# A change to a kernel

A Trainium2 kernel in raw Bass. Each change is traced through the code before it is run; then its result is given, and at the end why.

## The inputs

From the reference program:

~~~python
D_MODEL = 1024
BATCH = 1
SEQ = 256
DEPTH = 1
D_MIX = D_MODEL
ATTN_WIDTH = D_MIX // 2
CONV_WIDTH = D_MIX - ATTN_WIDTH
N_HEADS = 8
HEAD_DIM = ATTN_WIDTH // N_HEADS
CONV_KERNEL = 31
MOBA_BLOCK = 256
MOBA_TOPK = 3
Q_CHUNK = 64
ROPE_THETA = 10000.0
D_FF = -(-8 * D_MODEL // (3 * 256)) * 256
EPS = 1e-6
D_IN = 3 * ATTN_WIDTH + 2 * CONV_WIDTH
DEPTH_2 = 2
CHUNK = 64
Q_BLOCK = 128
N_MIXERS = 2
N_HEADS_2 = 16
HEAD_DIM_2 = 64
D_ATT = N_HEADS_2 * HEAD_DIM_2
SSM_GROUP = 16
D_SSM = D_MODEL
N_GROUPS = D_SSM // SSM_GROUP
STATE = 64
_FF_RAW = -(-8 * D_MODEL // 3)
D_FF_2 = -(-_FF_RAW // 256) * 256
N_FOX = (DEPTH_2 + 1) // 2
N_S5 = DEPTH_2 // 2
DT_MIN = 1e-3
DT_MAX = 1e-1
_drawn_inputs = setup_inputs
def setup_inputs(seed=0):
    out = dict(first_inputs(seed))
    for name, value in second_inputs(seed + 1).items():
        if name != "x":
            out[name + "_2"] = value
    return out
def setup_inputs(seed=0):
    import zlib
    import numpy as np
    out = dict(_drawn_inputs(seed))
    spreads = {}
    factors = {'norm1_g': 3.243,
     'glu_b': 3.31,
     'q_norm_g': 8.0,
     'k_norm_g': 8.0,
     'conv_ln_g': 3.288,
     'conv_ln_b': 3.356,
     'norm2_g': 2.704,
     'fox_q_gain_2': 4.9,
     'fox_k_gain_2': 4.862,
     's5_lam_re_2': 200.0,
     'mix_post_gain_2': 12.055,
     'ffn_pre_gain_2': 7.476,
     'ffn_post_gain_2': 42.208,
     's5_log_dt_2': 54.784,
     's5_lam_im_2': 50.032,
     's5_b_re_2': 64.0,
     's5_b_im_2': 64.0,
     's5_c_re_2': 64.0,
     's5_c_im_2': 64.0}
    for name, (base, spread) in spreads.items():
        noise = np.random.default_rng([zlib.crc32(name.encode()), seed]).standard_normal(out[name].shape)
        drawn = base * np.exp(spread * noise) if base else spread * noise
        out[name] = jnp.asarray(drawn.astype(out[name].dtype))
    for name, factor in factors.items():
        out[name] = (out[name] * factor).astype(out[name].dtype)
    return out
~~~

## The kernel

This version passes the check below. Parts that the changes do not touch are left out, as marked.

~~~python
import math
from contextlib import ExitStack
import numpy as np
import concourse.bass as bass
from concourse import mybir
F32 = mybir.dt.float32
F32R = mybir.dt.float32r
BF16 = mybir.dt.bfloat16
ACT = mybir.ActivationFunctionType
ALU = mybir.AluOpType
AX = mybir.AxisListType
P = 128
TOK = 256
RT = TOK // P
D = 1024
KT = D // P
# ... lines 17 to 20 left out
HD = 64
H1 = 8
# ... lines 23 to 28 stand in the diff
NCH = TOK // T
GB = 4
# ... lines 31 to 35 left out
class Program:
    def __init__(self, nc, ctx, io):
        self.nc, self.ctx, self.io = nc, ctx, io
# ... lines 39 to 71 left out
    def sem(self, name):
        shared, _ = self.resolve(name)
        if shared not in self.sems:
            self.sems[shared] = self.ctx.enter_context(self.nc.semaphore(shared))
        return self.sems[shared]
    def past(self, name, value):
        return self.sem(name), self.resolve(name)[1] + value
    def plan_units(self):
        io = self.io
# ... lines 81 to 104 left out
        w_in = io["w_in"][0]
# ... lines 106 to 120 left out
        ffn("f3", io["ffn_w_gate_2"][1], io["ffn_w_up_2"][1], io["ffn_w_down_2"][1])
    def place(self):
# ... lines 123 to 129 stand in the diff
            nonlocal cur
            t = at(name, shape, dt, cur)
            self.where[name] = cur
            cur += (int(np.prod(shape[1:])) * (2 if dt == BF16 else 4) + 31) // 32 * 32
            return t
        self.where = {}
        self.x = fixed("x_res", [P, RT, D], F32)
        self.nat = fixed("nat", [P, RT, D], F32)
        self.actH = fixed("actH", [P, KT, TOK], F32R)
        self.actL = fixed("actL", [P, KT, TOK], F32R)
# ... lines 140 to 143 left out
        self.ident = fixed("ident", [P, P], F32)
        self.ones = fixed("ones", [P, P], F32)
        self.tri = fixed("tri", [P, P], F32)
# ... lines 147 to 154 stand in the diff
        self.ss = fixed("ss", [P, 16], F32)
        self.rs = fixed("rs", [P, 16], F32)
# ... lines 157 to 159 left out
        self.qkg = fixed("qkg", [P, 4, HD], F32)
        self.nmax, self.rsum, self.rinv = (fixed(n, [P, RT, H2], F32) for n in ("nmax", "rsum", "rinv"))
# ... lines 162 to 172 left out
        work_bytes = 2 * 2048 + 2304 + 2 * 2304 + 2 * 2048 + 2 * 4096
        W0 = end - end % 32 - work_bytes
# ... lines 175 to 181 stand in the diff
        self.rtb = pen("rtb", [P, 2, GB, T, SC])
        self.ob = pen("ob", [P, 2, GB, T + 1, SC])
        self.otmp = pen("otmp", [P, GB, T + 1, SC])
# ... lines 185 to 200 stand in the diff
        self.cacc = pen("cacc", [P, 4, TOK])
        self.csig = pen("csig", [P, 4, TOK])
        self.qn, self.kn = pen("qn", [P, RT, AW]), pen("kn", [P, RT, AW])
        self.vn = pen("vn", [P, RT, AW])
        self.qt, self.kt1 = pen("qt1", [HD, H1, TOK]), pen("kt1", [HD, H1, TOK])
# ... lines 206 to 217 stand in the diff
        pen = Pen(R0, P0)
# ... lines 219 to 221 left out
        pen = Pen(R0)
# ... lines 223 to 233 left out
        pen = Pen(R0)
# ... lines 235 to 252 left out
        self.ps = ctx.enter_context(nc.psum_tensor("ps", [P, 8, 512], F32))
# ... lines 254 to 267 left out
    def split_high(self, act, n0, it=0):
        n = n0 + 4 * it
        act.wait_ge(self.landed[n0 % RAW], 16 * (n0 // RAW + 1) + 16 * it)
        if n0 >= RING:
            act.wait_ge(self.used, n - RING + 1)
        act.activation(self.whi[:, n0 % RING, :], self.wraw[:, n0 % RAW, :], ACT.Copy).then_inc(self.hi_done, 1)
    def split_low(self, dve, n0, it=0):
        n = n0 + 4 * it
        dve.wait_ge(self.hi_done, n + 1)
        dve.tensor_tensor(self.wlo[:, n0 % RING, :], self.wraw[:, n0 % RAW, :],
                          self.whi[:, n0 % RING, :].bitcast(F32), ALU.subtract).then_inc(self.lo_done, 1)
# ... lines 279 to 292 left out
    def mm_quarter(self, pe, n0, banks, half, k, ready=None):
# ... lines 294 to 308 left out
    def mm_half_k(self, pe, n0, banks, half, ready=None):
        for k in range(4):
            self.mm_quarter(pe, n0, banks, half, k, ready)
    def mm_k_pair(self, pe, n0, base, xh, xl, k0, kn, waits=()):
# ... lines 313 to 332 left out
    def pe_turn(self, pe, st, banks, n=KT, natural_ready=None):
        tp = self.sem(st + "_transposed")
        for kt in range(n):
            if kt >= len(banks):
                pe.wait_ge(*self.past(st + "_act_ready", kt - len(banks) + 1))
            for r in range(RT):
                if kt == 0:
                    pe.wait_ge(*self.past(st + "_nat_ready", r + 1))
                last = pe.transpose(self.tp_spot(kt, banks)[:, r * P:(r + 1) * P],
                                    self.nat[:, r, kt * P:(kt + 1) * P], self.ident[:])
            last.then_inc(tp, 1)
    def act_turn(self, act, st, banks, n=KT, gain=None):
        for kt in range(n):
            act.wait_ge(*self.past(st + "_transposed", kt + 1))
            g = 1.0 if gain is None else self.vec[:, gain + kt:gain + kt + 1]
            act.activation(self.actH[:, kt, :], self.tp_spot(kt, banks), ACT.Copy, scale=g)\
               .then_inc(self.sem(st + "_high_ready"), 1)
    def dve_turn(self, dve, st, banks, n=KT, gain=None):
        for kt in range(n):
            dve.wait_ge(*self.past(st + "_high_ready", kt + 1))
            hi = self.actH[:, kt, :].bitcast(F32)
            if gain is None:
                i = dve.tensor_tensor(self.actL[:, kt, :], self.tp_spot(kt, banks), hi, ALU.subtract)
            else:
                i = dve.scalar_tensor_tensor(self.actL[:, kt, :], self.tp_spot(kt, banks),
                                             self.vec[:, gain + kt:gain + kt + 1], hi, ALU.mult, ALU.subtract)
            i.then_inc(self.sem(st + "_act_ready"), 1)
    def act_squares(self, act, st, src, ready=None, values=None):
# ... lines 361 to 365 left out
    def pool_rstd(self, pool, st, n, mean_of, ready, value):
        pool.wait_ge(*self.past(ready, value))
        pool.tensor_scalar(self.rs[:, 0:n], self.ss[:, 0:n], 1.0 / mean_of, EPS, ALU.mult, ALU.add)\
            .then_inc(self.sem(st + "_var"), 1)
        pool.wait_ge(*self.past(st + "_var", 1))
        pool.tensor_tensor(self.rs[:, 0:n], self.rs[:, 0:n], self.mhalf[:, 0:n], ALU.pow)\
            .then_inc(self.sem(st + "_rstd"), 1)
# ... lines 373 to 393 left out
    def pe_pair(self, pe, st, n0, a, f0, it=0, f_step=0, ready=None):
# ... lines 395 to 401 left out
    def act_pair(self, act, st, n0, a, f0, it=0, f_step=0):
# ... lines 403 to 413 left out
    def dve_pair(self, dve, st, n0, a, f0, it=0, f_step=0):
# ... lines 415 to 428 left out
    def over_pairs(self, eng, one, prep=None):
# ... lines 430 to 437 left out
    def pe_ffn(self, pe, st, a, prep=False):
        n = self.first[st + ".up"]
        act_ready = st + "_act_ready"
        self.over_pairs(pe, lambda dn, f0, it, fs: self.pe_pair(
            pe, st, n + dn, a, f0, it, fs, act_ready if dn == 0 else None),
            (lambda b0, it, bs: self.pe_prep(pe, a, b0, it, bs)) if prep else None)
        n = self.first[st + ".down"]
        base = self.ffn_banks(a)[2]
        for i in range(FT // 2):
            if i == 0:
                pe.wait_ge(*self.past(act_ready, KT))
            pe.wait_ge(*self.past(st + "_glow", i + 1))
            self.mm_k_pair(pe, n + i, base, self.gH, self.gL, 2 * i, FT)
            if prep and i % 2 == 1:
                self.pe_prep(pe, a, FP + i // 2)
    def act_ffn(self, act, st, a, prep=False):
        n = self.first[st + ".up"]
        self.over_pairs(act, lambda dn, f0, it, fs: self.act_pair(act, st, n + dn, a, f0, it, fs),
                        (lambda b0, it, bs: self.act_prep(act, a, b0, it, bs)) if prep else None)
        n = self.first[st + ".down"]
        for i in range(FT // 2):
            if n + i + 2 < len(self.units) and i < FT // 2 - 1:
                self.split_high(act, n + i + 2)
            if prep and i % 2 == 1:
                self.act_prep(act, a, FP + i // 2)
    def dve_ffn(self, dve, st, a):
        n = self.first[st + ".up"]
        self.over_pairs(dve, lambda dn, f0, it, fs: self.dve_pair(dve, st, n + dn, a, f0, it, fs))
        n = self.first[st + ".down"]
        for i in range(FT // 2 - 1):
            if n + i + 2 < len(self.units):
                self.split_low(dve, n + i + 2)
# ... lines 470 to 527 left out
    def pe_attention(self, pe, st, heads, qt, kt, v, p, pt, sb, tb, o_at, between=None):
# ... lines 529 to 578 left out
    def dve_attention(self, dve, st, heads, pt, nmax, sb, tb, between=None):
# ... lines 580 to 595 left out
    def pe_heads(self, pe, st, src, heads, ready, value, banks, first_fill):
        pe.wait_ge(*self.past(ready, value))
        w = src.shape[-1]
        for f in range((heads[1] - heads[0]) // 2):
# ... lines 600 to 602 left out
            for i in range(2):
                for r in range(RT):
                    c = (2 * i + r) * P
                    last = pe.transpose(self.ps[0:w, banks[n % 2], c:c + P], src[:, r, heads[0] + 2 * f + i, :],
# ... lines 607 to 616 left out
class Chain:
    def __init__(self, eng, sem):
        self.eng, self.sem, self.n = eng, sem, 0
    def step(self, ins):
        ins.then_inc(self.sem, 1)
        self.n += 1
        return self.n
    def wait(self, n=None):
        self.eng.wait_ge(self.sem, self.n if n is None else n)
# ... lines 626 to 635 left out
        c.step(pool.affine_select(out=t, in_=t, compare_op=op, fill=fill, base=base,
                                  pattern=[[step, t.shape[-1]]], channel_multiplier=mult))
# ... lines 638 to 657 left out
def powers(c, pool, tr, ti, base, tmp1, tmp2, count):
# ... lines 659 to 662 left out
    c.wait()
# ... lines 664 to 673 left out
PI_C = float(np.float32(TWO_PI - PI_A - PI_B))
# ... lines 675 to 681 stand in the diff
    c.step(tt(s["th"], s["LI"], s["dt"], ALU.mult))
    c.wait()
# ... lines 684 to 687 left out
    for i, part in enumerate((PI_A, PI_B, PI_C)):
        c(ts(s["t"], s["k"], part, None, ALU.mult))
        c(tt(s["thr"], s["th"] if i == 0 else s["thr"], s["t"], ALU.subtract))
    ts(s["thr"], s["thr"], 3.1415925, -3.1415925, ALU.min, ALU.max).then_inc(m.sem("angle"), 1)
    c.step(tt(s["den"], s["LR"], s["LR"], ALU.mult))
    c.step(tt(s["m1"], s["LI"], s["LI"], ALU.mult))
    c.wait()
    tt(s["den"], s["den"], s["m1"], ALU.add).then_inc(m.sem("den"), 1)
# ... lines 696 to 708 left out
    c.wait()
# ... lines 710 to 712 left out
    c.wait()
    c(tt(s["nre"], s["nre"], s["sh"], ALU.subtract))
    for out, (a, b), (d, e), op in (("zr", ("nre", "LR"), ("ai", "LI"), ALU.add),
# ... lines 716 to 718 left out
        c(tt(s[out], s[out], s["t"], op))
# ... lines 720 to 734 stand in the diff
    for out, top, sign_t, bottom, sign_b, ks in (
# ... lines 736 to 739 left out
    c.wait()
# ... lines 741 to 763 left out
N1, N2, MIXPRE, FFNPRE, GLUB, DWB, LNG, LNB = 0, 8, 16, 32, 48, 56, 60, 64
# ... lines 765 to 767 left out
def build(nc, io, out):
    with ExitStack() as ctx:
        m = Program(nc, ctx, io)
        sem, ps, first = m.sem, m.ps, m.first
        nmax, rsum, rinv = m.nmax, m.rsum, m.rinv
# ... lines 773 to 803 left out
        @block.gpsimd
# ... lines 805 to 811 stand in the diff
                for r in range(RT):
                    g = m.qkg[:, i, :]
                    c.step(pool.tensor_tensor(m.ropeg[:, i, r, 0, :], m.rope[:, r, 0, :], g, ALU.mult))
                    for h in range(2):
                        a, b = slice(32 * h, 32 * h + 32), slice(32 - 32 * h, 64 - 32 * h)
                        last = pool.tensor_tensor(m.ropeg[:, i, r, 1, a], m.rope[:, r, 1, a], m.qkg[:, i, b],
                                                  ALU.mult)
                        if (i, r, h) == (1, RT - 1, 1):
                            last.then_inc(sem("rope_ready"), 1)
# ... lines 821 to 832 stand in the diff
                    m.pool_prep(pool, 1 + j, it, 2)
# ... lines 834 to 866 left out
        @block.tensor
# ... lines 868 to 894 stand in the diff
            m.pe_heads(pe, "a1", m.kn[:].rearrange("p r (h d) -> p r h d", d=HD), (0, H1), "k_ready", 2, (2, 3),
# ... lines 896 to 925 stand in the diff
            for r in range(RT):
                for k in range(KT):
# ... lines 928 to 931 left out
                    last = pe.matmul(o, xl, m.wfH[:, k, :], start=False, stop=(k == KT - 1))
            last.then_inc(sem("f_done"), 1)
# ... lines 934 to 987 left out
            for q in range(16):
                last = pe.transpose(ps[:, 4 + q // 4, (q % 4) * P:(q % 4 + 1) * P],
# ... lines 990 to 995 left out
            for j in range(4):
                for q in range(16):
                    last = pe.matmul(ps[:, j, q * NCH:(q + 1) * NCH], m.RTab[:, 16 * j + q, :], m.Uall[:, q, j, :],
# ... lines 999 to 1012 left out
            for q in range(16):
                for j in range(4):
                    o = ps[32 * j:32 * j + 32, 4 + q // 4, (q % 4) * P:(q % 4 + 1) * P]
                    pe.matmul(o, m.Uall[:, q, j, :], m.TTab[:, 16 * j + q, :], start=True, stop=False)
                    last = pe.matmul(o, m.X33[:, 16 * j + q, 0:NCH], m.OTab[:, 16 * j + q, :], start=False, stop=True)
                if q % 4 == 3:
                    last.then_inc(sem("y_done"), 1)
# ... lines 1020 to 1025 left out
            m.pe_turn(pe, "f3", (0, 1, 2, 3))
            m.pe_ffn(pe, "f3", 4)
# ... lines 1028 to 1070 stand in the diff
            m.split_high(act, 4)
            for j in range(4):
                act.wait_ge(m.used, first["u"] + 3 + j // 2)
# ... lines 1074 to 1085 stand in the diff
            act.activation(s5["sh"], s5["thr"], ACT.Sin, scale=0.5).then_inc(f5, 1)
            act.activation(s5["tt"], s5["lrc"], ACT.Tanh, scale=0.5).then_inc(f5, 1)
            act.wait_ge(*m.past("abs_angle", 1))
            act.activation(m.cosT[:], s5["ab"], ACT.Sin, scale=-1.0, bias=m.halfpi[:]).then_inc(f5, 1)
            act.activation(s5["eb"], s5["lrb"], ACT.Exp).then_inc(f5, 1)
            m.split_high(act, 6)
            m.split_high(act, 7)
            def head_squares(st, banks, unit, sq):
                act.wait_ge(m.used, unit)
                for r in range(RT):
                    act.activation(sq[:, r, :], ps[:, banks[r], :], ACT.Square).then_inc(sem(st + "_sq"), 1)
# ... lines 1097 to 1102 stand in the diff
            m.split_high(act, 10)
            m.split_high(act, 11)
            for r in range(RT):
                act.wait_ge(m.used, first["v"] + 2)
# ... lines 1107 to 1119 stand in the diff
                act.activation(m.csq[:, j, :], m.cacc[:, j, :], ACT.Silu, scale=m.vec[:, LNG + j:LNG + j + 1],
# ... lines 1121 to 1131 stand in the diff
               .then_inc(sem("wf_in"), 16)
            act.dma_start(m.fb[:], io["fox_b_f_2"].to_broadcast([P, H2])).then_inc(sem("fb_in"), 16)
            act.dma_start(m.gb[0][:], io["mix_post_gain_2"][0:1, :].to_broadcast([P, D])).then_inc(sem("gain0_in"), 16)
            act.dma_start(m.gb[1][:], io["ffn_post_gain_2"][0:1, :].to_broadcast([P, D])).then_inc(sem("gain1_in"), 16)
            m.act_squares(act, "fp", lambda r: m.x[:, r, :], "fp_x_ready", (1, 2))
            act.wait_ge(*m.past("wf_in", 16))
            act.activation(m.wfH[:], m.wf[:], ACT.Copy).then_inc(sem("wf_high"), 1)
# ... lines 1139 to 1141 left out
            act.activation(m.fl[:, 2], m.fl[:, 1], ACT.Exp, scale=-1.0).then_inc(sem("f_exp"), 1)
# ... lines 1143 to 1188 left out
            act.dma_start(m.gb[0][:], io["mix_post_gain_2"][1:2, :].to_broadcast([P, D])).then_inc(sem("gain0_in"), 16)
# ... lines 1190 to 1198 left out
            act.dma_start(m.dsk[:], io["s5_d_2"].to_broadcast([P, D])).then_inc(sem("d_in"), 16)
# ... lines 1200 to 1252 left out
            act.dma_start(m.gb[1][:], io["ffn_post_gain_2"][1:2, :].to_broadcast([P, D])).then_inc(sem("gain1_in"), 16)
# ... lines 1254 to 1277 left out
        def _(dve):
            c = Chain(dve, sem("dve_chain"))
# ... lines 1280 to 1286 stand in the diff
            for j in range(4):
                dve.wait_ge(*m.past("sig", j + 1))
                dve.scalar_tensor_tensor(m.hpad[:, j, TAPS - 1:], ps[:, j // 2, (j % 2) * TOK:(j % 2 + 1) * TOK],
                                         m.vec[:, GLUB + j:GLUB + j + 1], m.csig[:, j, :], ALU.add, ALU.mult)\
                   .then_inc(sem("glu"), 1)
            m.split_low(dve, 5)
            dve.wait_ge(*m.past("angle", 1))
            dve.scalar_tensor_tensor(s5["ab"], s5["thr"], -1.0, s5["thr"], ALU.mult, ALU.max)\
               .then_inc(sem("abs_angle"), 1)
            dve.wait_ge(*m.past("s5_functions", 3))
            c(dve.tensor_scalar(s5["r2"], s5["tt"], -1.0, 1.0, ALU.mult, ALU.add))
# ... lines 1298 to 1304 stand in the diff
                    k, j = taps_left.pop(0)
                    w = m.taps[:, 4 * k + j:4 * k + j + 1]
# ... lines 1307 to 1324 stand in the diff
                for r in range(RT):
                    rs = m.rs[:, 8 * r:8 * r + 8].unsqueeze(2).to_broadcast([P, 8, HD])
# ... lines 1327 to 1330 left out
                    for a in range(2):
                        s_ = m.ropeg[:, ki, r, 1:2, 32 * a:32 * a + 32].to_broadcast([P, 8, 32])
                        c.step(dve.tensor_tensor(hd(m.rtmp2[:])[:, :, 32 * a:32 * a + 32], halves[:, :, 1 - a, :], s_,
# ... lines 1334 to 1354 stand in the diff
                dve.tensor_tensor(m.nat[:, r, 0:AW].rearrange("p (h d) -> p h d", d=HD),
# ... lines 1356 to 1396 stand in the diff
            m.dve_turn(dve, "fp", (0, 1, 2, 3), gain=MIXPRE)
# ... lines 1398 to 1524 left out
            for r in range(RT):
                dve.wait_ge(*m.past(f"y_in{r}", 16))
                dve.wait_ge(*m.past("du", r + 1))
                dve.tensor_tensor(m.nat[:, r, :], m.nat[:, r, :], m.ud[:, r, :], ALU.add).then_inc(sem("y_sum"), 1)
# ... lines 1529 to 1542 left out
            m.dve_turn(dve, "f3", (0, 1, 2, 3), gain=FFNPRE + 8)
# ... lines 1544 to 1566 stand in the diff
    build(nc, io, out)
    r = run_bass_kernel_spmd(nc, [{f"in_{n}": a for n, a in arrays.items()}], core_ids=[0])
    return r.results[0]["out"]
~~~

## The check

Each version is built for the chip and then run in the instruction-level simulator with its race detector on. The run must end, and the outputs must be finite and agree with the reference within bounds. A version can fail by a data race, a semaphore race, a deadlock, NaN or inf, wrong values, a read of memory that it has not written, or a refusal by the build. The simulator fills memory that was never written with NaN and refuses most reads of bytes that still belong to an earlier tile.

## Change 1, to the kernel above

~~~diff
--- before.py
+++ after.py
@@ -23,6 +23,8 @@
 H2 = 16
 AW = H1 * HD
 TAPS = 31
+TAPG = 8
+VCOLS = 72
 NG = 64
 SC = 16
 T = 8
@@ -123,7 +125,6 @@
         nc, ctx = self.nc, self.ctx
         end = nc.sbuf_usable_end
         cur = (nc.sbuf_base + 63) // 64 * 64
-        self.region_end = end
         def at(name, shape, dt, offset):
             return nc.alloc_sbuf_tensor_at(name, shape, dt, offset=offset)
         def fixed(name, shape, dt):
@@ -147,8 +148,8 @@
         self.swap = fixed("swap", [P, P], F32)
         self.identb = fixed("identb", [P, P], BF16)
         self.maskb = fixed("maskb", [P, P], BF16)
-        self.vec = fixed("vec", [P, 68], F32)
-        self.taps = fixed("taps", [P, TAPS * 4], F32)
+        self.vectors = fixed("vectors", [P, VCOLS + TAPS * 4], F32)
+        self.vec, self.taps = self.vectors[:, 0:VCOLS], self.vectors[:, VCOLS:]
         self.mhalf = fixed("mhalf", [P, 16], F32)
         self.halfpi = fixed("halfpi", [P, 1], F32)
         self.zero1 = fixed("zero1", [P, 1], F32)
@@ -175,7 +176,8 @@
         P0 = W0 - prep_bytes
         pen = Pen(P0, W0)
         self.BB1, self.BB2 = pen("BB1", [P, NG, SC]), pen("BB2", [P, NG, SC])
-        self.C1, self.C2 = pen("C1", [P, NG, SC]), pen("C2", [P, NG, SC])
+        self.C12 = pen("C12", [P, 2, NG, SC])
+        self.C1, self.C2 = self.C12[:, 0], self.C12[:, 1]
         self.F1, self.F2 = pen("F1", [P, NG, T + 1]), pen("F2", [P, NG, T + 1])
         self.G1, self.G2 = pen("G1", [P, NG, T]), pen("G2", [P, NG, T])
         pen = Pen(W0)
@@ -185,16 +187,16 @@
         self.rsb = pen("rsb", [P, 2, GB, P])
         self.ksb = pen("ksb", [SC, 2, GB, 2 * P])
         pen = Pen(W0)
-        self.Bre, self.Bim = pen("Bre", [P, NG, SC]), pen("Bim", [P, NG, SC])
-        self.cnat = pen("cnat", [P, 2, 8, 2, HD])
+        self.Bri = pen("Bri", [P, 2, NG, SC])
         self.btmp = pen("btmp", [P, NG, SC])
-        self.BASELEFT = pen.cur
         pen = Pen(W0)
         self.AR, self.AI = pen("AR", [P, NG, T + 1]), pen("AI", [P, NG, T + 1])
         self.atmp, self.atmp2 = pen("atmp", [P, NG, 4]), pen("atmp2", [P, NG, 4])
         pen = Pen(self.where["postgain0"], self.where["postgain0"] + 8192)
-        self.small = {n: pen("s5_" + n, [P, NG]) for n in
-                      ("LR LI ldt dt lr th k t thr ab sh tt lrc lrb eb r1 r2 den rden em ar ai nre zr zi "
+        self.lamdt = pen("s5_lamdt", [P, 3, NG])
+        self.small = {n: self.lamdt[:, i] for i, n in enumerate(("LR", "LI", "ldt"))}
+        self.small |= {n: pen("s5_" + n, [P, NG]) for n in
+                      ("dt lr th k t thr ab sh tt lrc lrb eb r1 r2 den rden em ar ai nre zr zi "
                        "m1").split()}
         pen = Pen(R0, P0)
         self.hpad = pen("hpad", [P, 4, TAPS - 1 + TOK])
@@ -206,12 +208,11 @@
         self.p1 = pen("p1", [P, 2, 384])
         self.pt1 = pen("pt1", [P, 2, 384])
         self.ropeg = pen("ropeg", [P, 2, RT, 2, HD])
+        self.ctmp = pen("ctmp", [P, TOK])
+        self.dtaps = at("dtaps", [P, 2 * TAPG, P], F32, self.where["nat"])
         self.sq1 = at("sq1", [P, RT, AW], F32, self.where["csig"])
         self.csq = at("csq", [P, 4, TOK], F32, self.where["csig"])
         self.rope = at("rope", [P, RT, 2, HD], F32, self.where["pt1"] + 2048)
-        self.vrows = at("vrows", [68, P], F32, self.where["actH"])
-        self.taprows = at("taprows", [TAPS * 4, P], F32, self.where["actH"] + 512)
-        self.lamnat = at("lamnat", [NG, 2, 2, NG], F32, self.where["actH"] + 1024)
         self.diag = at("diag", [P, 2 * P], F32, self.where["p1"])
         self.rtmp = at("rtmp", [P, AW], F32, self.where["p1"])
         self.rtmp2 = at("rtmp2", [P, AW], F32, self.where["pt1"])
@@ -675,7 +676,7 @@
 ROUND = 12582912.0
 def pool_s5_scalars(m, c, pool):
     s = {k: v[:] for k, v in m.small.items()}
-    pool.wait_ge(*m.past("lam_out", 1))
+    pool.wait_ge(*m.past("lamdt_in", 16))
     pool.wait_ge(*m.past("dt", 1))
     tt, ts = pool.tensor_tensor, pool.tensor_scalar
     c.step(tt(s["lr"], s["LR"], s["dt"], ALU.mult))
@@ -720,15 +721,14 @@
         c(tt(s[out], s[out], s["rden"], ALU.mult))
 def pool_s5_inputs(m, c, pool):
     s = m.small
-    pool.wait_ge(*m.past("b_in", 64))
+    pool.wait_ge(*m.past("b_in", 16))
     z = [s[n][:].unsqueeze(2).to_broadcast([P, NG, SC]) for n in ("zr", "zi")]
-    cmul2 = ((m.BB1, m.Bre, z[0], m.Bim, z[1], ALU.subtract), (m.BB2, m.Bim, z[0], m.Bre, z[1], ALU.add))
-    for out, a, za, b, zb, op in cmul2:
-        c.step(pool.tensor_tensor(out[:], a[:], za, ALU.mult))
-        c(pool.tensor_tensor(m.btmp[:], b[:], zb, ALU.mult))
+    re, im = m.Bri[:, 0], m.Bri[:, 1]
+    for out, a, b, op in ((m.BB1, re, im, ALU.subtract), (m.BB2, im, re, ALU.add)):
+        c.step(pool.tensor_tensor(out[:], a, z[0], ALU.mult))
+        c(pool.tensor_tensor(m.btmp[:], b, z[1], ALU.mult))
         c(pool.tensor_tensor(out[:], out[:], m.btmp[:], op))
 def pool_s5_powers(m, c, pool):
-    pool.wait_ge(*m.past("c_out", 4))
     powers(c, pool, m.AR, m.AI, (m.small["ar"][:], m.small["ai"][:]), m.atmp, m.atmp2, T + 1)
     up, dn = slice(0, 64), slice(64, 128)
     rev = slice(T - 1, None, -1)
@@ -805,7 +805,7 @@
         def _(pool):
             c = pool_constants(m, pool)
             m.pool_rstd(pool, "n1", 2, D, "n1_squares", 2)
-            pool.wait_ge(*m.past("qk_in", 16 * 6))
+            pool.wait_ge(*m.past("qk_in", 16 * 2))
             for i in (0, 2):
                 c(pool.tensor_scalar(m.qkg[:, i, :], m.qkg[:, i, :], HD ** -0.5, None, ALU.mult))
             for i in range(2):
@@ -821,12 +821,30 @@
                         else:
                             c.step(last)
             pool_s5_scalars(m, c, pool)
+            pool.wait_ge(*m.past("vectors_in", 16))
+            pool.wait_ge(*m.past("glu", 3))
+            def conv(k0, k1):
+                acc = m.cacc[:, 2, :]
+                for k in range(k0, k1):
+                    w = m.taps[:, 4 * k + 2:4 * k + 3].to_broadcast([P, TOK])
+                    src, out = m.hpad[:, 2, k:k + TOK], acc if k == 0 else m.ctmp[:]
+                    c(pool.tensor_tensor(out, src, w, ALU.mult))
+                    if k == 0:
+                        c(pool.tensor_tensor(acc, acc, m.vec[:, DWB + 2:DWB + 3].to_broadcast([P, TOK]), ALU.add))
+                    elif k < TAPS - 1:
+                        c(pool.tensor_tensor(acc, acc, m.ctmp[:], ALU.add))
+                    else:
+                        pool.tensor_tensor(acc, acc, m.ctmp[:], ALU.add).then_inc(sem("conv_pool"), 1)
+            conv(0, 6)
             m.pool_rstd(pool, "q", 16, HD, "q_head_sums", 1)
+            conv(6, 14)
+            m.pool_rstd(pool, "k", 16, HD, "k_head_sums", 1)
+            conv(14, TAPS)
             pool_s5_inputs(m, c, pool)
-            m.pool_rstd(pool, "k", 16, HD, "k_head_sums", 1)
             m.pool_rstd(pool, "ln", 2, AW, "ln_head_sums", 1)
             pool_s5_powers(m, c, pool)
             m.pool_rstd(pool, "f1", 2, D, "f1_squares", 2)
+            pool.wait_ge(*m.past("c_in", 16))
             m.pool_prep(pool, 0)
             with pool.Fori(0, (FP - 1) // 2) as it:
                 for j in range(2):
@@ -868,27 +886,12 @@
         def _(pe):
             idn = m.ident
             pe.wait_ge(*m.past("consts", 1))
-            pe.wait_ge(*m.past("rows_in", 16 * 13))
-            for i in range(2):
-                pe.transpose(ps[:, 0, 64 * i:64 * i + 64], m.lamnat[:, i, :, :].rearrange("g a p -> g (a p)"),
-                             idn[0:NG, 0:NG])
-            pe.transpose(ps[:, 0, 128:196], m.vrows[:], idn[0:68, 0:68])
-            pe.transpose(ps[:, 0, 256:256 + 4 * TAPS], m.taprows[:], idn[0:4 * TAPS, 0:4 * TAPS])\
-              .then_inc(sem("rows_turned"), 1)
             m.pe_turn(pe, "n1", (4, 5, 6, 7))
             for i in range(4):
-                if i == 0:
-                    pe.wait_ge(*m.past("vec_out", 1))
                 m.mm_features(pe, first["u"] + i, i, ready="n1_act_ready" if i == 0 else None)
-            pe.wait_ge(*m.past("c_in", 64))
-            for i in range(2):
-                for t in range(8):
-                    last = pe.transpose(ps[:, 4 + 2 * i + t // 4, (t % 4) * P:(t % 4 + 1) * P],
-                                        m.cnat[:, i, t, :, :].rearrange("g a p -> g (a p)"), idn[:])
-            last.then_inc(sem("c_turned"), 1)
-            for name, banks, wait in (("q", (4, 5), ("c_out", 2)), ("k", (6, 7), ("c_out", 4)),
-                                      ("v", (0, 1), ("glu", 4))):
-                pe.wait_ge(*m.past(wait[0], wait[1]))
+            for name, banks in (("q", (4, 5)), ("k", (6, 7)), ("v", (0, 1))):
+                if name == "v":
+                    pe.wait_ge(*m.past("glu", 4))
                 for h in range(2):
                     m.mm_half_k(pe, first[name] + h, banks, h)
             m.pe_heads(pe, "a1", m.qn[:].rearrange("p r (h d) -> p r h d", d=HD), (0, H1), "q_ready", 2, (2, 3), 0)
@@ -896,30 +899,43 @@
                        H1 // 2)
             pe.wait_ge(*m.past("a1_heads_out", H1))
             pe.wait_ge(*m.past("v_out", 2))
+            def conv_and_norm(i):
+                h, part = divmod(i, 3)
+                if h < 4:
+                    for k in range(TAPG * h + 3 * part, min(TAPG * h + 3 * part + 3, TAPG * h + TAPG, TAPS)):
+                        if k % TAPG == 0:
+                            pe.wait_ge(*m.past("dtaps_ready", h + 1))
+                        last = pe.matmul(ps[:, 2, 0:TOK], m.dtaps[:, k % (2 * TAPG), :], m.hpad[:, 3, k:k + TOK],
+                                         start=(k == 0), stop=(k == TAPS - 1))
+                    if part == 2:
+                        last.then_inc(sem("conv_tensor"), 1)
+                elif (h, part) == (5, 0):
+                    pe.wait_ge(*m.past("conv_done", 1))
+                    pe.wait_ge(*m.past("conv_pool", 1))
+                    for j in range(4):
+                        last = pe.matmul(ps[:, 3, 0:TOK], m.ones[:], m.cacc[:, j, :], start=(j == 0), stop=(j == 3))
+                    last.then_inc(sem("ln_sum"), 1)
+                elif (h, part) == (7, 0):
+                    pe.wait_ge(*m.past("ln_sq", 1))
+                    for r in range(RT):
+                        for j in range(4):
+                            last = pe.matmul(ps[:, 3, r:r + 1], m.csq[:, j, r * P:(r + 1) * P], m.ones[:, 0:1],
+                                             start=(j == 0), stop=(j == 3))
+                    last.then_inc(sem("ln_second"), 1)
             m.pe_attention(pe, "a1", (0, H1), m.qt, m.kt1, m.vn, m.p1, m.pt1, (4, 5), (6, 7),
-                           lambda r, h: ps[:, r, h * HD:(h + 1) * HD])
-            m.pe_turn(pe, "ao", (6, 7), n=4)
-            pe.wait_ge(*m.past("conv_done", 1))
-            for j in range(4):
-                last = pe.matmul(ps[:, 4, 0:TOK], m.ones[:], m.cacc[:, j, :], start=(j == 0), stop=(j == 3))
-            last.then_inc(sem("ln_sum"), 1)
+                           lambda r, h: ps[:, r, h * HD:(h + 1) * HD], conv_and_norm)
+            m.pe_turn(pe, "ao", (0, 1, 2), n=4)
+            pe.wait_ge(*m.past("ln_diag", 2))
+            pe.matmul(ps[:, 3, 0:TOK], m.ones[:], m.diag[:], start=True, stop=True).then_inc(sem("ln_spread"), 1)
             n = first["o1"]
             ao = (("ao_act_ready", 1),)
-            m.mm_k_pair(pe, n, 0, m.actH, m.actL, 0, KT, ao)
-            pe.wait_ge(*m.past("ln_sq", 1))
-            for r in range(RT):
-                for j in range(4):
-                    last = pe.matmul(ps[:, 5, r:r + 1], m.csq[:, j, r * P:(r + 1) * P], m.ones[:, 0:1],
-                                     start=(j == 0), stop=(j == 3))
-            last.then_inc(sem("ln_second"), 1)
-            m.mm_k_pair(pe, n + 1, 0, m.actH, m.actL, 2, KT, (("ao_act_ready", 3),))
-            pe.wait_ge(*m.past("ln_diag", 2))
-            pe.matmul(ps[:, 4, 0:TOK], m.ones[:], m.diag[:], start=True, stop=True).then_inc(sem("ln_spread"), 1)
+            m.mm_k_pair(pe, n, 4, m.actH, m.actL, 0, KT, ao)
+            m.mm_k_pair(pe, n + 1, 4, m.actH, m.actL, 2, KT, (("ao_act_ready", 3),))
             pe.wait_ge(*m.past("cv_act_ready", 1))
-            m.mm_k_pair(pe, n + 2, 0, m.actH, m.actL, 4, KT)
-            m.mm_k_pair(pe, n + 3, 0, m.actH, m.actL, 6, KT)
-            m.pe_turn(pe, "f1", (4, 5, 6, 7))
-            m.pe_ffn(pe, "f1", 0, prep=True)
+            m.mm_k_pair(pe, n + 2, 4, m.actH, m.actL, 4, KT)
+            m.mm_k_pair(pe, n + 3, 4, m.actH, m.actL, 6, KT)
+            m.pe_turn(pe, "f1", (0, 1, 2, 3))
+            m.pe_ffn(pe, "f1", 4, prep=True)
             m.pe_turn(pe, "fp", (0, 1, 2, 3))
             pe.wait_ge(*m.past("fp_act_ready", KT))
             pe.wait_ge(*m.past("wf_split", 2))
@@ -1028,43 +1044,22 @@
         @block.scalar
         def _(act):
             s5 = {k: v[:] for k, v in m.small.items()}
-            rows = sem("rows_in")
-            for i, lam in enumerate((io["s5_lam_re_2"][0], io["s5_lam_im_2"][0])):
-                for a in range(2):
-                    act.dma_start(m.lamnat[:, i, a, :], lam).then_inc(rows, 16)
-            for at, v in ((N1, io["norm1_g"][0]), (N2, io["norm2_g"][0]), (GLUB, io["glu_b"][0]), (DWB, io["dw_b"][0]),
-                          (LNG, io["conv_ln_g"][0]), (LNB, io["conv_ln_b"][0])):
-                k = v.shape[0] // P
-                act.dma_start(m.vrows[at:at + k, :], v.rearrange("(k p) -> k p", p=P)).then_inc(rows, 16)
-            for at, v in ((MIXPRE, io["mix_pre_gain_2"]), (FFNPRE, io["ffn_pre_gain_2"])):
-                act.dma_start(m.vrows[at:at + 16, :], v.rearrange("l (k p) -> (l k) p", p=P)).then_inc(rows, 16)
-            act.dma_start(m.taprows[:], io["dw_w"][0].rearrange("k (j p) -> (k j) p", p=P)).then_inc(rows, 16)
-            act.dma_start(s5["ldt"], io["s5_log_dt_2"].to_broadcast([P, NG])).then_inc(sem("ldt_in"), 16)
+            for t, name in ((m.vectors, "vectors"), (m.lamdt, "lamdt")):
+                act.dma_start(t[:], io[name]).then_inc(sem(name + "_in"), 16)
             for r in range(RT):
                 act.wait_ge(*m.past(f"x_in{r}", 16))
                 act.activation(m.nat[:, r, :], m.x[:, r, :], ACT.Square, accum_out=m.ss[:, r:r + 1])\
                    .then_inc(sem("n1_squares"), 1)
-            act.wait_ge(*m.past("rows_turned", 1))
-            act.activation(s5["LR"], ps[:, 0, 0:64], ACT.Copy).then_inc(sem("lam_copy"), 1)
-            act.activation(s5["LI"], ps[:, 0, 64:128], ACT.Copy).then_inc(sem("lam_out"), 1)
-            act.activation(m.taps[:], ps[:, 0, 256:256 + 4 * TAPS], ACT.Copy).then_inc(sem("taps_out"), 1)
-            act.activation(m.vec[:], ps[:, 0, 128:196], ACT.Copy).then_inc(sem("vec_out"), 1)
             m.split_high(act, 0)
-            act.wait_ge(*m.past("vec_out", 1))
+            act.wait_ge(*m.past("vectors_in", 16))
             m.act_turn(act, "n1", (4, 5, 6, 7), gain=N1)
             m.split_high(act, 1)
-            for i, v in enumerate((io["q_norm_g"], io["k_norm_g"], io["fox_q_gain_2"], io["fox_k_gain_2"])):
-                act.dma_start(m.qkg[:, i, :], v.to_broadcast([P, HD])).then_inc(sem("qk_in"), 16)
-            for r in range(RT):
-                act.dma_start(m.rope[:, r, :, :], io["rope"][r * P:(r + 1) * P]).then_inc(sem("qk_in"), 16)
-            for i, v in enumerate((io["s5_c_re_2"][0], io["s5_c_im_2"][0])):
-                for a in range(2):
-                    act.dma_start(m.cnat[:, i, :, a, :], v.rearrange("(t g) c p -> (g c) t p", g=8))\
-                       .then_inc(sem("c_in"), 16)
-            for t, v in ((m.Bre, io["s5_b_re_2"][0]), (m.Bim, io["s5_b_im_2"][0])):
-                for a in range(2):
-                    act.dma_start(t[64 * a:64 * a + 64, :, :], v.rearrange("g p c -> p g c")).then_inc(sem("b_in"), 16)
-            act.wait_ge(*m.past("ldt_in", 16))
+            act.dma_start(m.qkg[:].rearrange("p a d -> p (a d)"), io["head_gains"].to_broadcast([P, 4 * HD]))\
+               .then_inc(sem("qk_in"), 16)
+            act.dma_start(m.rope[:], io["rope"]).then_inc(sem("qk_in"), 16)
+            act.dma_start(m.Bri[:], io["s5_b"]).then_inc(sem("b_in"), 16)
+            act.dma_start(m.C12[:], io["s5_c"]).then_inc(sem("c_in"), 16)
+            act.wait_ge(*m.past("lamdt_in", 16))
             act.activation(s5["dt"], s5["ldt"], ACT.Exp).then_inc(sem("dt"), 1)
             m.split_high(act, 2)
             m.split_high(act, 3)
@@ -1074,12 +1069,6 @@
                 act.activation(m.csig[:, j, :], ps[:, 2 + j // 2, (j % 2) * TOK:(j % 2 + 1) * TOK], ACT.Sigmoid,
                                bias=m.vec[:, GLUB + 4 + j:GLUB + 5 + j]).then_inc(sem("sig"), 1)
             m.split_high(act, 5)
-            act.wait_ge(*m.past("c_turned", 1))
-            for i, t in enumerate((m.C1, m.C2)):
-                for h in range(2):
-                    act.activation(t[:, 32 * h:32 * h + 32, :],
-                                   ps[:, 4 + 2 * i + h, :].rearrange("p (g c) -> p g c", c=SC), ACT.Copy)\
-                       .then_inc(sem("c_out"), 1)
             f5 = sem("s5_functions")
             act.wait_ge(*m.past("angle", 1))
             act.activation(m.sinT[:], s5["thr"], ACT.Sin).then_inc(f5, 1)
@@ -1097,6 +1086,14 @@
             act.wait_ge(*m.past("glu", 4))
             head_squares("q", (4, 5), first["q"] + 2, m.sq1)
             m.split_high(act, 8)
+            def tap_diagonals(g):
+                ks = range(TAPG * g, min(TAPG * g + TAPG, TAPS))
+                for k in ks:
+                    i = act.activation(m.dtaps[:, k % (2 * TAPG), :], m.ident[:], ACT.Copy,
+                                       scale=m.taps[:, 4 * k + 3:4 * k + 4])
+                i.then_inc(sem("dtaps_ready"), 1)
+            act.wait_ge(*m.past("n1_transposed", KT))
+            tap_diagonals(0)
             m.split_high(act, 9)
             act.wait_ge(*m.past("q_head_sums", 1))
             head_squares("k", (6, 7), first["k"] + 2, m.sq1)
@@ -1107,13 +1104,17 @@
                 act.activation(m.vn[:, r, :], ps[:, r, :], ACT.Copy).then_inc(sem("v_out"), 1)
             m.act_heads(act, "a1", m.qt, (0, H1), (2, 3), 0)
             m.act_heads(act, "a1", m.kt1, (0, H1), (2, 3), H1 // 2)
+            tap_diagonals(1)
             for h in range(H1):
                 m.act_attention(act, "a1", h, m.p1, rsum, nmax, (4, 5))
-            m.act_turn(act, "ao", (6, 7), n=4)
-            act.wait_ge(*m.past("ln_centred", 1))
-            act.activation(m.csq[:], m.cacc[:], ACT.Square).then_inc(sem("ln_sq"), 1)
+                if h < 2:
+                    act.wait_ge(*m.past("conv_tensor", h + 1))
+                    tap_diagonals(2 + h)
+                if h == 5:
+                    act.wait_ge(*m.past("ln_centred", 1))
+                    act.activation(m.csq[:], m.cacc[:], ACT.Square).then_inc(sem("ln_sq"), 1)
+            m.act_turn(act, "ao", (0, 1, 2), n=4)
             m.split_high(act, 12)
-            m.split_high(act, 13)
             act.wait_ge(*m.past("ln_second", 1))
             act.wait_ge(*m.past("ln_normed", 1))
             for j in range(4):
@@ -1121,11 +1122,12 @@
                                bias=m.vec[:, LNB + j:LNB + j + 1]).then_inc(sem("cv_silu"), 1)
             act.wait_ge(*m.past("cv_silu", 4))
             act.activation(m.actH[:, 4:8, :], m.csq[:], ACT.Copy).then_inc(sem("cv_high"), 1)
+            m.split_high(act, 13)
             m.split_high(act, 14)
             m.act_squares(act, "f1", lambda r: m.x[:, r, :], "f1_x_ready", (1, 2))
-            m.act_turn(act, "f1", (4, 5, 6, 7), gain=N2)
+            m.act_turn(act, "f1", (0, 1, 2, 3), gain=N2)
             m.split_high(act, 15)
-            m.act_ffn(act, "f1", 0, prep=True)
+            m.act_ffn(act, "f1", 4, prep=True)
             for i in range(2):
                 act.wait_ge(*m.past(f"prep_stored{i}", 48 * (NBLK // 2) + 1))
             act.dma_start(m.wf[:], io["fox_w_in_2"][0][:, 4 * D:4 * D + H2].rearrange("(k p) c -> p k c", p=P))\
@@ -1280,7 +1282,7 @@
             s5 = {k: v[:] for k, v in m.small.items()}
             m.dve_scale(dve, "n1")
             m.split_low(dve, 0)
-            dve.wait_ge(*m.past("vec_out", 1))
+            dve.wait_ge(*m.past("vectors_in", 16))
             m.dve_turn(dve, "n1", (4, 5, 6, 7), gain=N1)
             for i in range(1, 5):
                 m.split_low(dve, i)
@@ -1298,7 +1300,7 @@
             dve.reciprocal(s5["r1"], s5["r2"]).then_inc(sem("s5_recips"), 1)
             dve.wait_ge(*m.past("den", 1))
             dve.reciprocal(s5["rden"], s5["den"]).then_inc(sem("s5_recips"), 1)
-            taps_left = [(k, j) for k in range(TAPS) for j in range(4)]
+            taps_left = [(k, j) for k in range(TAPS) for j in range(2)]
             steps = {}
             def conv(count):
                 for _ in range(min(count, len(taps_left))):
@@ -1307,18 +1309,17 @@
                     src = m.hpad[:, j, k:k + TOK]
                     if k == 0:
                         if j == 0:
-                            dve.wait_ge(*m.past("taps_out", 1))
                             dve.wait_ge(*m.past("glu", 4))
                         i = dve.tensor_scalar(m.cacc[:, j, :], src, w, m.vec[:, DWB + j:DWB + j + 1], ALU.mult, ALU.add)
                     else:
                         c.wait(steps[j])
                         i = dve.scalar_tensor_tensor(m.cacc[:, j, :], src, w, m.cacc[:, j, :], ALU.mult, ALU.add)
                     steps[j] = c.step(i)
-            def head_norms(st, banks, t, ki):
+            def head_norms(st, banks, t, ki, unit):
                 dve.wait_ge(*m.past(st + "_sq", 2))
                 dve.reduce_sum(m.ss[:], m.sq1[:].rearrange("p r (h d) -> p (r h) d", d=HD), AX.X)\
                    .then_inc(sem(st + "_head_sums"), 1)
-                conv(6)
+                conv(4)
                 dve.wait_ge(*m.past(st + "_rstd", 1))
                 dve.wait_ge(*m.past("rope_ready", 1))
                 hd = lambda a: a.rearrange("p (h d) -> p h d", d=HD)
@@ -1334,21 +1335,36 @@
                                                  ALU.mult))
                     c.wait()
                     dve.tensor_tensor(t[:, r, :], t[:, r, :], m.rtmp2[:], ALU.add).then_inc(sem(st + "_ready"), 1)
+                    m.split_low(dve, unit + r)
                     dve.wait_ge(*m.past(st + "_ready", r + 1))
-            conv(8)
+            conv(6)
             m.split_low(dve, 6)
-            conv(8)
+            conv(4)
             m.split_low(dve, 7)
-            head_norms("q", (4, 5), m.qn, 0)
-            m.split_low(dve, 8)
-            m.split_low(dve, 9)
-            head_norms("k", (6, 7), m.kn, 1)
-            m.split_low(dve, 10)
-            conv(8)
-            m.split_low(dve, 11)
-            conv(12)
-            m.dve_attention(dve, "a1", (0, H1), m.pt1, nmax, (4, 5), (6, 7), lambda h: conv(9))
-            c.wait()
+            head_norms("q", (4, 5), m.qn, 0, 8)
+            conv(4)
+            head_norms("k", (6, 7), m.kn, 1, 10)
+            def conv_and_norm(h):
+                if h < 5:
+                    conv(12)
+                if h == 4:
+                    dve.wait_ge(*m.past("conv_tensor", 4))
+                    c.wait()
+                    dve.tensor_scalar(m.cacc[:, 3, :], ps[:, 2, 0:TOK], m.vec[:, DWB + 3:DWB + 4], None, ALU.add)\
+                       .then_inc(sem("conv_done"), 1)
+                if h == 5:
+                    dve.wait_ge(*m.past("ln_sum", 1))
+                    dve.scalar_tensor_tensor(m.cacc[:], ps[:, 3:4, 0:TOK].to_broadcast([P, 4, TOK]), -1.0 / AW,
+                                             m.cacc[:], ALU.mult, ALU.add).then_inc(sem("ln_centred"), 1)
+                if h == 7:
+                    dve.wait_ge(*m.past("ln_second", 1))
+                    dve.tensor_copy(m.ss[:, 0:2], ps[:, 3, 0:2]).then_inc(sem("ln_head_sums"), 1)
+            m.dve_attention(dve, "a1", (0, H1), m.pt1, nmax, (4, 5), (6, 7), conv_and_norm)
+            dve.wait_ge(*m.past("ln_rstd", 1))
+            dve.wait_ge(*m.past("a1_turned", H1))
+            for r in range(RT):
+                dve.tensor_scalar(m.diag[:, r * P:(r + 1) * P], m.ident[:], m.rs[:, r:r + 1], None, ALU.mult)\
+                   .then_inc(sem("ln_diag"), 1)
             dve.wait_ge(*m.past("a1_out", H1))
             c(dve.reciprocal(rinv[:, :, 0:H1], rsum[:, :, 0:H1]))
             for r in range(RT):
@@ -1356,41 +1372,29 @@
                                   ps[:, r, :].rearrange("p (h d) -> p h d", d=HD),
                                   rinv[:, r, 0:H1].unsqueeze(2).to_broadcast([P, H1, HD]), ALU.mult)\
                    .then_inc(sem("ao_nat_ready"), 1)
-            m.dve_turn(dve, "ao", (6, 7), n=4)
-            conv(200)
-            c.wait()
-            dve.memset(m.zero1[:], 0.0).then_inc(sem("conv_done"), 1)
-            dve.wait_ge(*m.past("ln_sum", 1))
-            dve.scalar_tensor_tensor(m.cacc[:], ps[:, 4:5, 0:TOK].to_broadcast([P, 4, TOK]), -1.0 / AW, m.cacc[:],
-                                     ALU.mult, ALU.add).then_inc(sem("ln_centred"), 1)
+            m.dve_turn(dve, "ao", (0, 1, 2), n=4)
             m.split_low(dve, 12)
-            dve.wait_ge(*m.past("ln_second", 1))
-            dve.tensor_copy(m.ss[:, 0:2], ps[:, 5, 0:2]).then_inc(sem("ln_head_sums"), 1)
-            dve.wait_ge(*m.past("ln_rstd", 1))
-            for r in range(RT):
-                dve.tensor_scalar(m.diag[:, r * P:(r + 1) * P], m.ident[:], m.rs[:, r:r + 1], None, ALU.mult)\
-                   .then_inc(sem("ln_diag"), 1)
-            m.split_low(dve, 13)
             dve.wait_ge(*m.past("ln_spread", 1))
-            dve.tensor_tensor(m.cacc[:], m.cacc[:], ps[:, 4:5, 0:TOK].to_broadcast([P, 4, TOK]), ALU.mult)\
+            dve.tensor_tensor(m.cacc[:], m.cacc[:], ps[:, 3:4, 0:TOK].to_broadcast([P, 4, TOK]), ALU.mult)\
                .then_inc(sem("ln_normed"), 1)
             dve.wait_ge(*m.past("cv_high", 1))
             dve.tensor_tensor(m.actL[:, 4:8, :], m.csq[:], m.actH[:, 4:8, :].bitcast(F32), ALU.subtract)\
                .then_inc(sem("cv_act_ready"), 1)
+            m.split_low(dve, 13)
             m.split_low(dve, 14)
             def residual(st, base):
                 for r in range(RT):
                     xr = m.x[:, r, :].rearrange("p (a b) -> p a b", a=2)
                     dve.tensor_tensor(xr, xr, m.acc_row(base, r), ALU.add).then_inc(sem(st + "_x_ready"), 1)
             dve.wait_ge(m.used, first["o1"] + 4)
-            residual("f1", 0)
+            residual("f1", 4)
             m.dve_scale(dve, "f1")
-            m.dve_turn(dve, "f1", (4, 5, 6, 7), gain=N2)
+            m.dve_turn(dve, "f1", (0, 1, 2, 3), gain=N2)
             m.split_low(dve, 15)
-            m.dve_ffn(dve, "f1", 0)
+            m.dve_ffn(dve, "f1", 4)
             n = first["fox"]
             dve.wait_ge(m.used, n)
-            residual("fp", 4)
+            residual("fp", 0)
             dve.wait_ge(*m.past("wf_high", 1))
             dve.tensor_tensor(m.wfL[:], m.wf[:], m.wfH[:].bitcast(F32), ALU.subtract).then_inc(sem("wf_split"), 2)
             m.dve_scale(dve, "fp")
@@ -1544,23 +1548,39 @@
             m.split_low(dve, n + 5)
             m.dve_ffn(dve, "f3", 4)
             m.dve_postnorm(dve, "pf1", 0, m.gb[1], "gain1_in", 32)
-_INS = ["x", "w_in", "norm1_g", "glu_b", "q_norm_g", "k_norm_g", "dw_w", "dw_b", "conv_ln_g", "conv_ln_b", "w_out",
-        "norm2_g", "w_gate", "w_up", "w_down", "fox_w_in_2", "fox_b_f_2", "fox_q_gain_2", "fox_k_gain_2",
-        "fox_w_out_2", "s5_w_in_2", "s5_log_dt_2", "s5_lam_re_2", "s5_lam_im_2", "s5_b_re_2", "s5_b_im_2",
-        "s5_c_re_2", "s5_c_im_2", "s5_d_2", "s5_w_glu_2", "s5_w_out_2", "mix_pre_gain_2", "mix_post_gain_2",
-        "ffn_pre_gain_2", "ffn_post_gain_2", "ffn_w_gate_2", "ffn_w_up_2", "ffn_w_down_2"]
+BIG = ["x", "w_in", "w_out", "w_gate", "w_up", "w_down", "fox_w_in_2", "fox_b_f_2", "fox_w_out_2", "s5_w_in_2",
+       "s5_d_2", "s5_w_glu_2", "s5_w_out_2", "mix_post_gain_2", "ffn_post_gain_2", "ffn_w_gate_2", "ffn_w_up_2",
+       "ffn_w_down_2"]
 def rope_table():
     pos = np.arange(TOK, dtype=np.float32)
     inv = np.float32(10000.0) ** (-np.arange(0, HD, 2, dtype=np.float32) / np.float32(HD))
     ang = pos[:, None] * inv[None, :]
     cos, sin = np.cos(ang), np.sin(ang)
-    return np.stack([np.concatenate([cos, cos], 1), np.concatenate([-sin, sin], 1)], 1).astype(np.float32)
+    table = np.stack([np.concatenate([cos, cos], 1), np.concatenate([-sin, sin], 1)], 1).astype(np.float32)
+    return table.reshape(RT, P, 2, HD).transpose(1, 0, 2, 3)
+def lay_out(inputs):
+    a = {name: np.asarray(inputs[name]) for name in inputs}
+    pieces = lambda v: v.reshape(-1, P).T
+    twice = lambda v: np.concatenate([v, v], 0)
+    vec = [pieces(a[n]) for n in ("norm1_g", "norm2_g", "mix_pre_gain_2", "ffn_pre_gain_2", "glu_b", "dw_b",
+                                  "conv_ln_g", "conv_ln_b")]
+    vec.append(np.zeros((P, VCOLS - 68), np.float32))
+    taps = a["dw_w"][0].reshape(TAPS, 4, P).transpose(2, 0, 1).reshape(P, TAPS * 4)
+    arrays = {name: a[name] for name in BIG}
+    arrays["vectors"] = np.concatenate(vec + [taps], 1)
+    arrays["lamdt"] = np.stack([twice(a["s5_lam_re_2"][0].T), twice(a["s5_lam_im_2"][0].T),
+                                np.broadcast_to(a["s5_log_dt_2"], (P, NG))], 1)
+    arrays["head_gains"] = np.concatenate([a[n].reshape(1, HD) for n in ("q_norm_g", "k_norm_g", "fox_q_gain_2",
+                                                                          "fox_k_gain_2")], 1)
+    arrays["s5_b"] = np.stack([twice(a[n][0].transpose(1, 0, 2)) for n in ("s5_b_re_2", "s5_b_im_2")], 1)
+    arrays["s5_c"] = np.stack([twice(a[n][0].transpose(2, 0, 1)) for n in ("s5_c_re_2", "s5_c_im_2")], 1)
+    arrays["rope"] = rope_table()
+    return {name: np.ascontiguousarray(v) for name, v in arrays.items()}
 def kernel(**inputs):
     import concourse.bacc as bacc
     from concourse.bass_utils import run_bass_kernel_spmd
     nc = bacc.Bacc("TRN2", target_bir_lowering=False, num_devices=1)
-    arrays = {name: np.ascontiguousarray(inputs[name]) for name in _INS}
-    arrays["rope"] = rope_table()
+    arrays = lay_out(inputs)
     io = {name: nc.dram_tensor(f"in_{name}", a.shape, mybir.dt.from_np(a.dtype), kind="ExternalInput").ap()
           for name, a in arrays.items()}
     out = nc.dram_tensor("out", (1, TOK, D), F32, kind="ExternalOutput").ap()
~~~

### Trace

1. Hunks in order:
- Constants: `TAPG = 8`, `VCOLS = 72`; `region_end` dropped.
- `vec`/`taps` become views of `vectors`; `C1`/`C2` views of `C12`; `Bri` replaces `Bre`/`Bim`; `LR`/`LI`/`ldt` views of `lamdt`.
- New `ctmp` (1024 bytes) and `dtaps` over `nat`; row staging in `actH` goes.
- Pool: waits `lamdt_in`, `b_in` 16, `qk_in` 32, `c_in`; does conv channel group 2, signals `conv_pool`.
- PE: row and C transposes go; conv group 3 in bank 2, norm sums in bank 3 inside attention; `ao` turn on banks 0-2; o1 on 4-7; f1 with base argument 4.
- ACT: fewer DMAs, `tap_diagonals`, `csq` at head 5, split 13 moved.
- DVE: conv groups 0 and 1, norm steps inside attention, splits moved into `head_norms`, the `zero1` memset gone.
- Host: `lay_out`.

2. Does the host layout match the offsets? The pieces have 8, 8, 16, 16, 8, 4, 4, 4 columns, so they start at 0, 8, 16, 32, 48, 56, 60, 64, which are `N1, N2, MIXPRE, FFNPRE, GLUB, DWB, LNG, LNB`. The total is 68, padded by 4 to 72; 124 tap columns follow at index 4k+j, from `transpose(2, 0, 1)` of (31, 4, 128). `lamdt` is [128, 3, 64], both lambdas transposed and doubled. `s5_b` goes g,p,c to p,g,c and `s5_c` goes g,c,p to p,g,c, each doubled and stacked at axis 1; these match `Bri` and `C12`. `rope` is [128, 2, 2, 64]. Layout closes.

3. Space: `vectors` takes 784 bytes, padded to 800; before, 288 + 512 = 800. `C12` and `lamdt` equal their parts. `dtaps` is 16·128·4 = 8192 bytes, exactly `nat`. `ctmp` adds 1024 bytes to the pen ending at `P0`; R0 is left out, so that total cannot be formed.

4. Who writes the new names before their first read? ACT waits `vectors_in` 16 before `act_turn`, and its later tap reads follow. DVE waits it before `dve_turn`; Pool waits it before conv. `lamdt_in` is waited by ACT before `dt` and by Pool before `LR`. `c_in` stands before `pool_prep`. `qk_in` receives two DMAs of 16 and is waited at 32, the full sum. No partial DMA count is used.

5. Removed waits: q matmuls on banks 4,5 formerly waited `c_out`. Banks 4-7 hold the n1 transposes. `mm_features` takes `n1_act_ready`; its body is left out, but contracting all eight pieces needs all eight, each signalled after DVE's read. So q and k find free banks. v still waits `glu` 4, after DVE's last read of banks 0,1.

6. Can `dtaps` overwrite live `nat`? ACT waits `n1_transposed` KT before group 0, so PE has read `nat`; `ident` is covered through `consts` before those transposes. Group 0 uses slots 0-7, group 1 slots 8-15, group 2 slots 0-7 after `conv_tensor` 1, group 3 slots 8-14 after `conv_tensor` 2. PE waits `dtaps_ready` h+1 at k = 0, 8, 16, 24. Only the last activation of a group increments; the Trainium skill's PSUM page describes ScalarE's queue as strict FIFO. The attention result enters `nat` after DVE waited `conv_tensor` 4, so the alias is ordered.

7. PE taps by hand: h=0 gives 0-2, 3-5, 6-7; h=2 gives 16-18, 19-21, 22-23; h=3 gives 24-26, 27-29, 30. `last` exists at every part 2, `start` falls only at k=0 and `stop` at k=30. Bank 2 had head transposes, and `a1_heads_out` H1 is waited first. The output banks are 0 and 1, so no other group's start clears bank 2's bits.

8. Bank 3: `ln_sum` is read by DVE for `ln_centred`; `ln_second` writes after `ln_sq`, which follows `ln_centred`. The r=1 start clears written bits of the bank, but r=0 is finished and its data stays, as the Trainium skill's PSUM page states. DVE copies it, Pool makes `ln_rstd`, DVE makes `diag`, and `ln_spread` waits `ln_diag` 2. Ordered.

9. `diag` lies over `p1`. Could PE still be transposing `p1`? DVE waits `a1_turned` H1 and has already finished its own attention copies. `diag` covers 1024 bytes of the 1536-byte first slot.

10. DVE conv counts: 62 steps. Before attention 6+4+4+4+4 = 22; heads 0-3 add up to 48, so the list is empty before the head-4 `c.wait()`. Group 3 gets its bias from the bank 2 read, then `conv_done`. Pool's group 2 takes taps 0-5, 6-13, 14-30, each op chained through `c`, and tap 30 gives `conv_pool`. Its source is covered by `glu` 3. PE waits both signals before reading `cacc`.

11. Does anything wait in a ring? Pool's q and k statistics sit between conv portions and depend on head sums that need no Pool conv. ACT after head 0 waits for PE part 2 of head 0; after head 5 it waits `ln_centred`, which needs PE at (5,0), which needs DVE at head 4, which needs `conv_tensor` 4 from (3,2). PE at (7,0) needs ACT's head-5 square. Each points to an earlier head. The exact place of `between(i)` in `pe_attention` is left out; a lag of one head would matter.

12. Splits: DVE's order is 8,9 in q, 10,11 in k, then 12, 13, 14, 15; ACT's is the same. DVE low 9 needs high 9, which ACT issues before waiting `q_head_sums`, already given. Units 12 and 13 are o1's third and fourth; PE's third needs `cv_act_ready`, which DVE signals before low 13. ACT's 13 follows `cv_high`. No loop.

13. `ao` on banks 0-2: the first transpose to bank 0 waits `nat_ready` 1, after DVE's read of bank 0; bank 1 is written only after `nat_ready` 2. Piece 3 waits `act_ready` 1 before reusing bank 0. Bank 2 was read before `conv_done`. o1 in 4-7 follows all score and transpose reads. f1's turn on 0-3 starts after `residual("f1", 4)`, and `fp` reads base 0, the half that f3's turn and argument 4 also pair. `pe_prep` is left out; only its half changes.

14. The removed memset of `zero1` was its one printed writer. It carried `conv_done`; whether constants fill it too is left out, and no printed line reads it.

15. No printed access lacks an order or a writer. The riskiest new access is `dtaps` over `nat`, closed by `n1_transposed` KT and `conv_tensor`; the remaining doubts are the unseen attention interleave and the pen limit. The forecast is a pass.

Verdict before the run: it passes the check (chance of passing: 71 in 100).

### Result

The version passed the check.

## Why change 1 passed

A near version was refused by the build:

~~~text
ValueError: I-581: Engine Pool is invalid for TensorScalarPtr instruction. Must be DVE. A scalar_tensor_tensor runs only on the Vector engine (DVE), and the compiler refuses the program. Use nc.vector.scalar_tensor_tensor
  line 1583, in kernel: build(nc, io, out)
  line 805, in build: @block.gpsimd
  line 834, in _: conv(0, 6)
  line 833, in conv: c(pool.scalar_tensor_tensor(m.cacc[:, 2, :], src, w, m.cacc[:, 2, :], ALU.mult, ALU.add))
~~~

From that version to this one (the hunks that bear on the fault; 11 others are left out):

~~~diff
--- before.py
+++ after.py
@@ -211,4 +209,5 @@
         self.pt1 = pen("pt1", [P, 2, 384])
         self.ropeg = pen("ropeg", [P, 2, RT, 2, HD])
+        self.ctmp = pen("ctmp", [P, TOK])
         self.dtaps = at("dtaps", [P, 2 * TAPG, P], F32, self.where["nat"])
         self.sq1 = at("sq1", [P, RT, AW], F32, self.where["csig"])
@@ -826,10 +825,15 @@
             pool.wait_ge(*m.past("glu", 3))
             def conv(k0, k1):
+                acc = m.cacc[:, 2, :]
                 for k in range(k0, k1):
-                    w, src = m.taps[:, 4 * k + 2:4 * k + 3], m.hpad[:, 2, k:k + TOK]
+                    w = m.taps[:, 4 * k + 2:4 * k + 3].to_broadcast([P, TOK])
+                    src, out = m.hpad[:, 2, k:k + TOK], acc if k == 0 else m.ctmp[:]
+                    c(pool.tensor_tensor(out, src, w, ALU.mult))
                     if k == 0:
-                        c(pool.tensor_scalar(m.cacc[:, 2, :], src, w, m.vec[:, DWB + 2:DWB + 3], ALU.mult, ALU.add))
+                        c(pool.tensor_tensor(acc, acc, m.vec[:, DWB + 2:DWB + 3].to_broadcast([P, TOK]), ALU.add))
+                    elif k < TAPS - 1:
+                        c(pool.tensor_tensor(acc, acc, m.ctmp[:], ALU.add))
                     else:
-                        c(pool.scalar_tensor_tensor(m.cacc[:, 2, :], src, w, m.cacc[:, 2, :], ALU.mult, ALU.add))
+                        pool.tensor_tensor(acc, acc, m.ctmp[:], ALU.add).then_inc(sem("conv_pool"), 1)
             conv(0, 6)
             m.pool_rstd(pool, "q", 16, HD, "q_head_sums", 1)
~~~

The place that could most easily have broken is channel group 2 of the depthwise convolution, moved to Pool. Its per-partition weight must be applied by an instruction that Pool accepts. The passing version multiplies with `c(pool.tensor_tensor(out, src, w, ALU.mult))`, where `w` is `m.taps[:, 4 * k + 2:4 * k + 3].to_broadcast([P, TOK])` and `out` is `m.ctmp[:]` for k above 0. It then adds with `pool.tensor_tensor(acc, acc, m.ctmp[:], ALU.add)`.

The near version fused both into `pool.scalar_tensor_tensor(m.cacc[:, 2, :], src, w, m.cacc[:, 2, :], ALU.mult, ALU.add)`. The message quotes exactly that call, reached through `conv(0, 6)`, and says `scalar_tensor_tensor` "runs only on the Vector engine (DVE)". That rule comes from the message.

`ctmp` is reused at every tap after the first, and the chained steps order the product, the add and the next product. The last add signals `conv_pool` itself, and PE waits for it before reading `cacc`.

The build refused the near version at this call, so the differences in the 11 hunks left out were not run.

On a chip. No chip run of this version is shown, and a pass in the simulator leaves that open.

The trace in hindsight. The forecast was right. Step 10 comes nearest: it follows Pool's chained ops to `conv_pool`, but does not test whether Pool may run them, which is the near version's fault.
Step 11 is false in "Each points to an earlier head": ACT after head 0 waits for PE part (0,2), DVE at 5 waits for PE (5,0), ACT at 5 waits for DVE at 5, and DVE at 7 waits for PE (7,0), all the same index. Its "head sums that need no Pool conv" is false for k: DVE makes `k_head_sums` only after its wait on `q_rstd`, which Pool gives after `conv(0, 6)`; this closes no ring, because that portion needs nothing from k.
The pass settles, for the checker, the pen limit of step 3, the attention interleave of step 11 and the bank halves of step 13. Steps 3, 5, 11 and 13 rested partly on left-out lines; step 12's unit numbers rest on the left-out plan.

To carry over. When per-channel multiply-accumulate work moves from the Vector engine to Pool, check each instruction form against the engine: here `scalar_tensor_tensor` is refused on Pool, while `tensor_tensor` with a broadcast weight and a scratch buffer builds and passes.
